# A change to a kernel

A Trainium2 kernel in raw Bass. Each change is traced through the code before it is run; then its result is given, and at the end why.

## The inputs

From the reference program:

~~~python
D_MODEL = 1024
BATCH = 1
SEQ = 512
DEPTH = 2
GRID_W = 64
CTX_LEN = 256
Q_BLOCK = 128
WINDOW = 128
ROPE_BASE = 10000.0
EPS = 1e-6
NEG_INF = -1e30
MLA_HEADS = 8
MLA_NOPE = 64
MLA_ROPE = 32
MLA_V = 64
MLA_Q_RANK = 256
MLA_KV_RANK = 256
GQA_HEADS = 8
GQA_KV_HEADS = 2
GQA_DIM = 64
WIN_HEADS = 8
WIN_KV_HEADS = 2
WIN_DIM = 64
CONV_CH = 512
CONV_K = 3
AB_MIX = MLA_HEADS * MLA_V + GQA_HEADS * GQA_DIM
AB_SPLIT = (MLA_Q_RANK, MLA_KV_RANK, MLA_ROPE,
            GQA_HEADS * GQA_DIM, GQA_KV_HEADS * GQA_DIM, GQA_KV_HEADS * GQA_DIM,
            AB_MIX)
AB_IN = sum(AB_SPLIT)
CD_MIX = WIN_HEADS * WIN_DIM + CONV_CH
CD_SPLIT = (WIN_HEADS * WIN_DIM, WIN_KV_HEADS * WIN_DIM, WIN_KV_HEADS * WIN_DIM,
            CONV_CH, CONV_CH, CONV_CH, CD_MIX)
CD_IN = sum(CD_SPLIT)
PLE_DIM = 256
HEAD_DIM = 128
MIX_WIDTH = D_MODEL
N_HEADS_A = MIX_WIDTH // (2 * HEAD_DIM)
A_QK_DIM = HEAD_DIM // 2
A_V_DIM = HEAD_DIM
N_HEADS_B = MIX_WIDTH // (2 * HEAD_DIM)
QBLK = 128
def setup_inputs(seed=0):
    out = dict(first_inputs(seed))
    for name, value in second_inputs(seed + 1).items():
        if name != "x":
            out[name + "_2"] = value
    return out
def setup_inputs(seed=0):
    import zlib
    import numpy as np
    out = dict(_drawn_inputs(seed))
    spreads = {}
    factors = {'mla_cq_gain': 8.0,
     'mla_ckv_gain': 3.149,
     'mla_q_gain': 8.0,
     'mla_k_gain': 8.0,
     'gqa_q_gain': 8.0,
     'gqa_k_gain': 8.0,
     'win_q_gain': 8.0,
     'win_k_gain': 8.0,
     'win_sink': 8.0,
     'norm_g_2': 5.91,
     'b_forget_2': 8.0,
     'qn_a_2': 8.0,
     'kn_a_2': 8.0,
     'qn_b_2': 8.0,
     'kn_b_2': 8.0,
     'lam_q1_2': 8.0,
     'lam_k1_2': 8.0,
     'lam_q2_2': 2.894,
     'subln_g_2': 8.0,
     'qn_c_2': 8.0,
     'kn_c_2': 8.0}
    for name, (base, spread) in spreads.items():
        noise = np.random.default_rng([zlib.crc32(name.encode()), seed]).standard_normal(out[name].shape)
        drawn = base * np.exp(spread * noise) if base else spread * noise
        out[name] = jnp.asarray(drawn.astype(out[name].dtype))
    for name, factor in factors.items():
        out[name] = (out[name] * factor).astype(out[name].dtype)
    return out
~~~

## The kernel

This version passes the check below. Parts that the changes do not touch are left out, as marked.

~~~python
import math
from contextlib import ExitStack
import numpy as np
import concourse.bass as bass
from concourse import mybir
F32 = mybir.dt.float32
F32R = mybir.dt.float32r
I32 = mybir.dt.int32
ACT = mybir.ActivationFunctionType
ALU = mybir.AluOpType
AX = mybir.AxisListType
P = 128
D = 1024
KT = D // P
NX, NC = 4, 2
NT = NX + NC
XT = list(range(NX))
CT = list(range(NX, NT))
ALL = XT + CT
CW = 512
RAW, SPL = 3, 2
# ... lines 22 to 54 left out
    sel = np.zeros((P, 2))
# ... lines 56 to 60 left out
        self.chunks, self.units, self.splits = [], [], 0
    def chunk(self, name, w, tiles, lhs, evac, split=True, form="row", kts=KT, slabs=2):
# ... lines 63 to 71 left out
def build(nc, io, out, known):
# ... lines 73 to 79 left out
    def to(name, key, by=1):
        s = sem(name)
        counts[name] += by
        assert (name, key) not in noted, (name, key)
        noted[name, key] = counts[name]
        return s, by
    def at(name, key):
        if known is None:
            return sem(name), 1
        return sem(name), known[name, key]
    with ctx:
        def sb(name, shape, dt=F32):
            return ctx.enter_context(nc.sbuf_tensor(name, shape, dt))
        def same_place(*tensors):
            sizes, made = [], []
            for group in tensors:
                inner = ExitStack()
                made.append([inner.enter_context(nc.sbuf_tensor(n, s, d)) for n, s, d in group])
                inner.close()
                sizes.append(sum(4 * math.prod(s[1:]) for _, s, _ in group))
            ctx.enter_context(nc.sbuf_tensor(tensors[0][0][0] + "_place", [P, max(sizes) // 4], F32))
            return [t for group in made for t in group]
        ident = sb("ident", [P, P])
# ... lines 103 to 107 left out
        mod_b = sb("mod_b", [P, 2, 24])
        modc = sb("modc", [P, 2, 24, 2])
# ... lines 110 to 116 left out
        sel = sb("sel", [P, 2])
        silu_pad = sb("silu_pad", [P, KT, 32])
# ... lines 119 to 128 left out
        row_ssq = sb("row_ssq", [P, 2, 8])
        row_rstd = sb("row_rstd", [P, 8])
# ... lines 131 to 138 left out
        ang, turns, mod_row = same_place([("ang", [P, NX, 24], F32), ("turns", [P, NX, 24], F32)], [("mod_row", [P, P], F32)])
        rx = sb("rx", [P, NT, D])
        rz = sb("rz", [P, NT, D])
        gate = sb("gate", [P, 2, D])
# ... lines 143 to 151 stand in the diff
            [("kTg", [P, 2, NT * P], F32R), ("qTl", [P, 2, NT * P], F32R), ("kTl", [P, 2, NT * P], F32R)],
            [("beside_hi", [P, KT, NT * P], F32), ("k_beside", [P, KT, NT * P], F32)],
            [("kTw", [P, KT, NT * P], F32R)])
# ... lines 155 to 170 stand in the diff
        colb, colc = buf6, buf3
        colh = cq[:, :, :].rearrange("p t n -> p (t n)")[:, 0:NX * CW].rearrange("p (c n) -> p c n", c=NX)
        colz = rz[:, 0:NX, CW:D]
        psum = ctx.enter_context(nc.psum_tensor("psum", [P, 8, 512], F32))
        psum_flat = psum[:, :, :].rearrange("p b n -> p (b n)")
        tri, ones = gate[:, 1, 0:P], gate[:, 1, P:2 * P]
        def raw_of(u):
            s_, w_ = u["id"] % RAW, u["chunk"]["width"]
# ... lines 179 to 202 left out
        ST = {}
        def stage(name, items):
            ST[name] = [plan.chunk(f"{name}{i}" if len(items) < 10 else f"{name}_{i}", *it[0], **it[1]) for i, it in enumerate(items)]
        def mod_stage(name, parts):
            stage(name, [((io["mod_w"][i][:, m * P:(m + 1) * P], [0], "silu_c", ("dve", "mod")),
# ... lines 208 to 215 stand in the diff
        wuq, wukv = io["mla_w_uq"][0], io["mla_w_ukv"][0]
        stage("up", [proj(wuq[:, 0:384], ALL, "cT0", ("act", "mq0"), kts=2), proj(wuq[:, 384:768], ALL, "cT0", ("act", "mq1"), kts=2),
                     proj(wukv[:, 0:512], ALL, "cT2", ("act", "mkv0"), kts=2), proj(wukv[:, 512:1024], ALL, "cT2", ("act", "mkv1"), kts=2)])
        mod_stage("modb", [(0, m) for m in range(16, 24)] + [(1, m) for m in range(24)])
        stage("out1", [proj(wout1[:, a:a + 512], tiles, "hT", ("dve", f"res{a // 512}")) for tiles in (XT, CT) for a in (0, 512)])
# ... lines 221 to 248 left out
                    first_bank += len(c["tiles"])
# ... lines 250 to 252 left out
        for u in plan.units:
# ... lines 254 to 256 left out
            s_ = min(range(slots), key=lambda i: -1 if latest[i] is None else latest[i]["split"])
# ... lines 258 to 280 left out
        def modulation_of(i, k, t):
            s_ = int(t in CT)
# ... lines 283 to 298 left out
        turns_at = {
# ... lines 300 to 304 left out
            ("out3", 1, 2): [("g3", 0, 2)], ("out3", 1, 3): [("g3", 2, 4)],
            ("sig3", 0, 1): [("g3", 4, 6)], ("sig3", 0, 2): [("g3", 6, 8)],
            ("in4", 0, -1): [("h4", 0, 4)], ("in4", 0, 1): [("h4", 4, 6)], ("in4", 0, 2): [("h4", 6, 8)],
            ("out4", 0, 3): [("p4", 0, 2)],
# ... lines 309 to 315 stand in the diff
            turns_at["out1", 0, u] = [("m1", 2 * u + 2, 2 * u + 4, XT)]
            turns_at["out1", 1, u] = [("m1", 2 * u + 2, 2 * u + 4, CT)]
        del turns_at["in2", 0, 2]
# ... lines 319 to 329 left out
        def groups_of(name, k0, k1, tiles=None):
            return [(k, g) for k in range(k0, k1) for g in turn[name]["groups"] if tiles is None or g == tiles]
# ... lines 332 to 334 left out
        for name in turn:
            for k in range(turn[name]["slabs"]):
                n_ = len(turn[name]["groups"])
                early = any(where[2] == -1 and item[0] == name and item[1] <= k < item[2]
                            for where, items in turns_at.items() for item in items)
                for i, g in enumerate(turn[name]["groups"]):
# ... lines 341 to 347 stand in the diff
        def units_of(name):
            if name in ("gqa", "mla"):
                return [(h, t) for h in range(8) for t in (0, 4, 1, 5, 2, 3)]
# ... lines 351 to 432 left out
        def preps_of(name):
            out_, d = [], (P if name in STACKED else DK[name])
            qT, kT, _, _ = temps(name)
# ... lines 436 to 469 left out
        def parts_of(name, p_):
            key, _, _, tiles, dst, d = p_
# ... lines 472 to 482 left out
            return ("heads_copied_v" if p_[0] in [q_[0] for q_ in prep_times(name)[-1]] else "heads_copied", (name, p_[0]))
        BEFORE = {"gqa": {("up", 2): (0, 2), ("up", 3): (2, 4)}, "win": {("in2", 5): (0, 2), ("in2", 6): (2, 3)},
                  "diff": {("in3", 7): (0, 1), ("in3", 8): (1, 2)}, "odd": {("in4", 6): (0, 1), ("in4", 7): (1, 2)}}
# ... lines 486 to 491 stand in the diff
            return [(name, p_) for name, where in BEFORE.items() if place in where
                    for p_ in prep_times(name)[-1][slice(*where[place])]]
        def next_heads(name, j):
# ... lines 495 to 527 left out
        def rope_parts(kind, view, t):
            if kind == "grid64":
                v = view.rearrange("p h (b s x) -> p h b s x", b=2, s=2)
                c_, s_ = grid64[:, 0, t], grid64[:, 1, t]
            elif kind == "grid32":
                v = view[:, :, 64:96].rearrange("p h (b s x) -> p h b s x", b=2, s=2)
                c_, s_ = grid32[:, 0, t], grid32[:, 1, t]
            else:
# ... lines 536 to 539 left out
                s_ = sin2[:, t, a:a + half_].unsqueeze(1)
# ... lines 541 to 544 left out
        def evac_of(cname, t):
            return ("evac_" + CHUNK_OF[cname]["evac"][0], (cname, t))
        def last_unit(name, h):
            return max(j for j, (a, _) in enumerate(units_of(name)) if a == h)
# ... lines 549 to 555 stand in the diff
                kind, h = ("mla", 2 * k + 1) if k < 4 else ("gqa", 2 * (k - 4) + 1)
                return [("mixed", (kind, last_unit(kind, h)))]
            if name == "m2":
                return [("mixed", ("win", last_unit("win", 2 * k + 1)))]
# ... lines 560 to 574 left out
        def ahead_of(name):
            return [u for c in ST[name] for u in c["units"]][:SPL]
# ... lines 577 to 591 left out
        def _(eng):
            def load(dst, src, name, key):
                few = name in ("load_small", "load_c")
                eng.dma_start(dst, src, allow_slow_non_contiguous=few).then_inc(*to(name, key, 16))
            def weights(u):
                c, s = u["chunk"], u["id"] % RAW
                if u["id"] >= RAW:
                    before = plan.units[u["id"] - RAW]
                    if before["split"] is None:
                        eng.wait_ge(*at("unit_used", before["id"]))
                    else:
                        eng.wait_ge(*at("split_lo", before["id"]))
                src = c["w"][u["k0"] * P:(u["k0"] + u["slabs"]) * P, :].rearrange("(k p) n -> p k n", p=P)
                load(raw_of(u), src, f"load_w{s}", u["id"])
# ... lines 606 to 610 left out
            load(cvec[0:8, :], io["c"][0].rearrange("(k p) -> k p", p=P), "load_c", 0)
            load(cvec[8:16, :], io["c_ctx"].rearrange("(k p) -> k p", p=P), "load_c", 1)
            load(ident[:, :], io["k_ident"], "load_c", 2)
# ... lines 614 to 625 stand in the diff
                      (bias_causal[:, :], io["k_bias_causal"]), (bias_window[:, :], io["k_bias_window"]),
                      (freq[:, :], io["k_freq"][0].partition_broadcast(P)),
                      (pos_i[:, :], io["positions_2"][0].rearrange("(t p) -> p t", p=P)),
                      (gain_c[:, 0, :], io["norm_g_2"][0].rearrange("(k p) -> p k", p=P)),
                      (gain_c[:, 1, :], io["norm_g_2"][1].rearrange("(k p) -> p k", p=P)),
# ... lines 631 to 638 stand in the diff
            for c in ST["in1"][1:]:
                for u in c["units"]:
                    weights(u)
# ... lines 642 to 650 left out
            for t in CT:
                eng.wait_ge(*at(*summed("out1", t, 1)))
# ... lines 653 to 680 left out
        def _(eng):
            reader = {}
            def bank_free(b):
                if b in reader:
                    eng.wait_ge(*at(*reader[b]))
            def turn_group(name, k, g):
                b = bank_of[name, k, g[0]]
                for w_ in dict.fromkeys(w_ for t in g for w_ in turn_ready(name, t, k)):
                    eng.wait_ge(*at(*w_))
                bank_free(b)
                for n_, t in enumerate(g):
                    mm = eng.transpose(psum[:, b, n_ * P:(n_ + 1) * P], turn[name]["rows"](t, k), ident[:, :])
                mm.then_inc(*to("turned", (name, k, g[0])))
                reader[b] = ("turn_lo", (name, k, g[0]))
            def product(c, operand_ready, groups_beside):
                hi, lo, slab0 = lhs_of[c["lhs"]]
                w = c["width"]
                for i, u in enumerate(c["units"]):
# ... lines 699 to 701 left out
                    groups, n_tiles = groups_beside(i), len(c["tiles"])
                    for n_, t in enumerate(c["tiles"]):
# ... lines 704 to 707 left out
                        for k in range(2):
# ... lines 709 to 720 left out
                            mm = eng.matmul(dst, a[1], ww[0], start=False, stop=last_)
                        if end:
                            reader[b] = evac_of(c["name"], t)
# ... lines 724 to 729 stand in the diff
                known_slabs = set()
                def operand_ready(slab, tiles):
                    if name == "out2" and slab == 4 and slab not in known_slabs:
                        known_slabs.add(slab)
                        eng.wait_ge(*at("conv", ("lo", 3)))
                    for k in (slab, slab + 1):
                        for g in turn[operand[name]]["groups"]:
                            if (k, g[0]) in known_slabs or (name == "out2" and k >= 4) or not set(g) & set(tiles):
                                continue
                            known_slabs.add((k, g[0]))
                            eng.wait_ge(*at("turn_lo", (operand[name], k, g[0])))
                def groups_at(ci, i):
                    return [(item[0], k, g) for item in turns_at.get((name, ci, i), []) for k, g in groups_of(*item)]
                for ci, c in enumerate(ST[name]):
                    for group in groups_at(ci, -1) if name != "in1" else ():
                        turn_group(*group)
# ... lines 746 to 766 stand in the diff
                bank_free(b)
                w_ = raw_of(u)
                for k in range(KT):
                    q = 32 * (k % 4)
                    mm = eng.matmul(psum[q:q + 32, b, 0:P], silu_pad[:, k, :], w_[:, k, :], start=k < 4, stop=k >= 4)
                mm.then_inc(*to("unit_used", u["id"]))
                reader[b] = ("mod_rows", c["name"])
            def turn_modulation(c):
# ... lines 775 to 777 left out
                eng.matmul(psum[:, b, 0:2], mod_row[:, :], sel[:, :], start=True, stop=True).then_inc(*to("mod_turned", c["name"]))
                reader[b] = evac_of(c["name"], 0)
            def spread_gate(i, s, j):
                eng.wait_ge(*at("evac_dve", (last_of_mod[i]["name"], 0)))
                bank_free(7)
                for k in range(4):
                    col = modc[:, i, 16 + 4 * j + k, s:s + 1].broadcast_to([P, P])
                    mm = eng.matmul(psum[:, 7, k * P:(k + 1) * P], col, ident[:, :], start=True, stop=True)
                mm.then_inc(*to("spread", (i, s, j)))
                reader[7] = ("spread_copied", (i, s, j))
            def keep_clock(n_):
                bank_free(6)
                for _ in range(n_):
                    mm = eng.transpose(psum[:, 6, 0:P], ident[:, :], ident[:, :])
                kept[0] += 1
                mm.then_inc(*to("clock_kept", kept[0]))
            kept = [0]
            def running_sums():
# ... lines 796 to 800 left out
                mm = eng.matmul(psum[:, 7, 16:32], ones, gates, start=True, stop=True)
# ... lines 802 to 811 left out
            def prep(name, p_):
                key, _, rows, tiles, _, d = p_
# ... lines 814 to 821 left out
                for n_, t in enumerate(tiles):
                    mm = eng.transpose(psum[0:m_, b, n_ * P:(n_ + 1) * P], rows(t), ident[:, :])
                mm.then_inc(*to("heads_turned", (name, key)))
                reader[b] = copied(name, p_)
            def attention(name):
# ... lines 827 to 835 left out
                for j in range(n_units + lag + 1):
                    if j < n_units:
# ... lines 838 to 862 left out
                        for a, b, c0 in spans:
# ... lines 864 to 867 left out
                            elif name in PARTED:
                                eng.matmul(dst, q_, ks(a, b), start=True, stop=False)
                                eng.matmul(dst, q_, kTl[0:dk, h % 2, a:b], start=False, stop=False)
                                mm = eng.matmul(dst, qTl[0:dk, h % 2, t * P:(t + 1) * P], ks(a, b), start=False, stop=True)
                            else:
                                mm = eng.matmul(dst, q_, ks(a, b), start=True, stop=name != "fox")
                            if name == "fox":
                                mm = eng.matmul(dst, fq[:, h % 2, t * P:(t + 1) * P], fk[:, h % 2, a:b], start=False, stop=True)
# ... lines 876 to 885 left out
                    if lag <= j < n_units + lag:
# ... lines 887 to 890 left out
                        for b0, b1, bk in ((0, nb0, 4), (nb0, nb, 5)):
# ... lines 892 to 894 left out
                            for b in range(b0, b1):
                                mm = eng.transpose(psum[:, bk, (b - b0) * P:(b - b0 + 1) * P], pr[:, i % 2, b * P:(b + 1) * P], ident[:, :])
                            mm.then_inc(*to("probs_turned", (name, i, int(b0 > 0))))
                            reader[bk] = ("probs_a" if b0 == 0 else "probs_b", (name, i))
                    if lag < j:
# ... lines 900 to 906 left out
                        for n_, b in enumerate(bl):
                            mm = eng.matmul(psum[:, 6, 0:dv], prT[:, i % 2, n_ * P:(n_ + 1) * P], v_rows(name, h, b),
                                            start=n_ == 0, stop=n_ == len(bl) - 1)
                        mm.then_inc(*to("product_v", (name, i)))
# ... lines 911 to 920 left out
            eng.wait_ge(*at("load_c", 3))
            eng.transpose(psum[:, 6, 0:48], mod_b_rows, ident[0:48, 0:48]).then_inc(*to("mod_b_turned", 0))
            eng.wait_ge(*at("silu_c", 0))
# ... lines 924 to 930 stand in the diff
            attention("mla")
            products("out1")
            products("in2")
# ... lines 934 to 947 left out
        def _(eng):
            def split_hi(u):
                w = u["chunk"]["width"]
                eng.wait_ge(*at(f"load_w{u['id'] % RAW}", u["id"]))
                before = slot_before(u)
                if before is not None:
                    eng.wait_ge(*at("product", before))
                eng.activation(hi_of(u)[:, :, 0:w], wraw[:, u["id"] % RAW, :, 0:w], ACT.Copy).then_inc(*to("split_hi", u["id"]))
# ... lines 956 to 979 left out
            def evacuate(c, t, n_):
                b, w, kind = c["banks"][n_], c["width"], c["evac"][1]
                eng.wait_ge(*at("product", (c["name"], t)))
                src, scale = psum[:, b, 0:w], 1.0
                if c["name"][:3] in ("in3", "in4"):
                    scale = row_rstd[:, t:t + 1]
# ... lines 986 to 995 left out
                for n2, (a, b2, dst, fn) in enumerate(parts):
                    key = (c["name"], t) if n2 == len(parts) - 1 else (c["name"], t, n2)
                    eng.activation(dst, src[:, a:b2], fn, scale=scale).then_inc(*to("evac_act", key))
            def ahead(name):
                for u in ahead_of(name):
                    split_hi(u)
            def turn_hi(name, k0, k1, tiles=None):
                tr = turn[name]
                hi, _, s0 = tr["dst"]
                for k, g in groups_of(name, k0, k1, tiles):
                    b = bank_of[name, k, g[0]]
                    if "affine" in tr:
                        eng.wait_ge(*at("turn_affine", (name, k, g[0])))
                    else:
                        eng.wait_ge(*at("turned", (name, k, g[0])))
                    scale = gain_c[:, tr["gain"], k:k + 1] if "gain" in tr else 1.0
                    eng.activation(hi[:, s0 + k, g[0] * P:(g[-1] + 1) * P], psum[:, b, 0:len(g) * P], ACT.Copy, scale=scale)\
                       .then_inc(*to("turn_hi", (name, k, g[0])))
            def products(*names, beside=None, then=None):
                done = ahead_of(names[0])
                flat = [(name, i, n_, u) for name in names for i, c in enumerate(ST[name]) for n_, u in enumerate(c["units"])]
                def evacuations(c):
                    if c["evac"][0] == "act":
# ... lines 1019 to 1024 stand in the diff
                    if u not in done:
                        split_hi(u)
                    if m > 0:
# ... lines 1028 to 1034 stand in the diff
                            prep(*what)
                    if beside is not None:
                        beside((name, i, n_))
                if then is not None:
# ... lines 1039 to 1041 left out
            def prep(name, p_):
                key, _, _, tiles, dst, d = p_
# ... lines 1044 to 1049 left out
            def square_rows(tag, tiles, halves=(0, 1)):
                for j in halves:
                    for t in tiles:
                        for w_ in rows_ready[tag](t, j):
                            eng.wait_ge(*at(*w_))
                        eng.activation(rz[:, t, j * CW:(j + 1) * CW], rx[:, t, j * CW:(j + 1) * CW], ACT.Square,
                                       accum_out=row_ssq[:, j, t:t + 1]).then_inc(*to("row_squares", (tag, j, t)))
            def attention(name):
# ... lines 1058 to 1060 left out
                for j in range(len(units) + lag):
# ... lines 1062 to 1102 left out
                    if name == "win" and r == 5 and 0 <= c < NX:
                        eng.wait_ge(*at("convolved", c))
                        eng.activation(hTh[:, 4 + c, 0:CW], colb[:, c, :], ACT.Copy).then_inc(*to("conv_hi", c))
            def mod_rows(c):
# ... lines 1107 to 1110 left out
                eng.activation(mod_row[:, :], psum[:, c["banks"][0], 0:P], ACT.Copy).then_inc(*to("mod_rows", c["name"]))
            def spread(i, s_, j):
                if (i, j) == (1, 0):
                    for j2 in range(2):
                        eng.wait_ge(*at("evac_dve", (f"out1{j2}", XT[-1])))
                eng.wait_ge(*at("spread", (i, s_, j)))
                eng.activation(gate[:, s_, j * CW:(j + 1) * CW], psum[:, 7, :], ACT.Copy).then_inc(*to("spread_copied", (i, s_, j)))
            eng.wait_ge(*at("load_c", 3))
            eng.activation(silu_tmp, cvec, ACT.Silu).then_inc(*to("silu_c", 0))
            eng.wait_ge(*at("mod_b_turned", 0))
            eng.activation(mod_b[:, :, :].rearrange("p i k -> p (i k)"), psum[:, 6, 0:48], ACT.Copy).then_inc(*to("mod_b_copied", 0))
# ... lines 1122 to 1131 stand in the diff
            loads = [0]
            def tables(where):
                if where == ("up", 2, 0):
                    exp_table()
# ... lines 1136 to 1138 left out
                eng.activation(sin2[:, :, :], turns[:, :, :], ACT.Sin).then_inc(*to("sin", 0))
# ... lines 1140 to 1154 left out
            def log_gates(where):
                if where == ("in3", 0, 3):
                    square_rows("3", XT)
                if where == ("in3", 7, 2):
                    eng.wait_ge(*at("vector", ("fabs",)))
                    eng.activation(fexp[:, :, :], fexp[:, :, :], ACT.Exp, scale=-1.0).then_inc(*to("f_exp", 0))
# ... lines 1161 to 1171 left out
        def _(eng):
            last = [None]
            def note(name, key):
                last[0] = (name, key)
                return to(name, key)
            def after_last():
                if last[0] is not None:
                    eng.wait_ge(*at(*last[0]))
            step = [0]
            def small():
                step[0] += 1
                return note("vector", ("step", step[0]))
            def first_guess(y, x):
                eng.tensor_scalar(y.bitcast(I32), x.bitcast(I32), -0.5, float(0x5F3759DF), ALU.mult, ALU.add).then_inc(*small())
            def refine(y, x, n_, name=None):
                t_ = newton[:, 0:n_]
# ... lines 1188 to 1199 left out
            def norm_stats(name, tiles):
                view, h, d, _, _, _ = norms[name]
# ... lines 1202 to 1213 left out
            def norm_scale(name, t, i):
                view, h, d, g, _, _ = norms[name]
# ... lines 1216 to 1223 left out
            def norm_rope(name, t):
                view, h, d, _, _, kind = norms[name]
                if kind is None or t not in XT:
                    return
                x1, x2, c_, s_ = rope_parts(kind, view(t), t)
                _, _, nb, hf = x1.shape
# ... lines 1230 to 1241 left out
                eng.tensor_tensor(x2, x2, t2, ALU.add).then_inc(*note("vector", ("normed", name, t)))
            def norm(name, *tiles):
                tiles = tiles or norms[name][4]
                norm_stats(name, tiles)
                for i, t in enumerate(tiles):
                    norm_scale(name, t, i)
# ... lines 1248 to 1254 stand in the diff
                eng.tensor_scalar(row_ssq[:, 0, a:b], row_ssq[:, 0, a:b], 1.0 / D, EPS, ALU.mult, ALU.add).then_inc(*small())
                inverse_root(row_rstd[:, a:b], row_ssq[:, 0, a:b], b - a, ("row_rstd", tag if a == 0 else tag + "c"))
            def scaled_rows(tag, tiles):
                after_last()
                for t in tiles:
                    eng.tensor_scalar(rz[:, t, :], rx[:, t, :], row_rstd[:, t:t + 1], None, ALU.mult)\
                       .then_inc(*note("vector", ("rows", tag, t)))
            def turn_lo(name, k0, k1, tiles=None):
                tr = turn[name]
                hi, lo, s0 = tr["dst"]
                todo = groups_of(name, k0, k1, tiles)
                def affine(k, g):
                    b = bank_of[name, k, g[0]]
                    eng.wait_ge(*at("turned", (name, k, g[0])))
                    sc, sh = tr["affine"](k, g[0])
                    part = psum[:, b, 0:len(g) * P]
                    eng.tensor_scalar(part, part, sc, sh, ALU.mult, ALU.add).then_inc(*note("turn_affine", (name, k, g[0])))
                if "affine" in tr:
                    after_last()
                    affine(*todo[0])
                for n_, (k, g) in enumerate(todo):
                    b = bank_of[name, k, g[0]]
                    if "affine" in tr and n_ + 1 < len(todo):
                        affine(*todo[n_ + 1])
                    cols = slice(g[0] * P, (g[-1] + 1) * P)
                    eng.wait_ge(*at("turn_hi", (name, k, g[0])))
                    out_, x, h_ = lo[:, s0 + k, cols], psum[:, b, 0:len(g) * P], f32(hi[:, s0 + k, cols])
                    if "gain" in tr:
                        eng.scalar_tensor_tensor(out=out_, in0=x, scalar=gain_c[:, tr["gain"], k:k + 1], in1=h_,
                                                 op0=ALU.mult, op1=ALU.subtract).then_inc(*note("turn_lo", (name, k, g[0])))
                    else:
                        eng.tensor_tensor(out_, x, h_, ALU.subtract).then_inc(*note("turn_lo", (name, k, g[0])))
# ... lines 1287 to 1314 left out
            def products(name, ci=None):
                for i, c in enumerate(ST[name]):
                    if ci is not None and i != ci:
                        continue
                    for u in range(-1, len(c["units"])):
                        for tr in turns_at.get((name, i, u), []):
                            turn_lo(*tr)
                    if c["evac"][0] == "dve":
                        for m, t in enumerate(c["tiles"]):
                            evacuate(c, t, m)
# ... lines 1325 to 1354 left out
            def attention(name, beside=lambda j: None):
# ... lines 1356 to 1361 left out
                for j in range(len(units) + lag + 1):
# ... lines 1363 to 1388 left out
                    if lag < j:
# ... lines 1390 to 1400 left out
                        if name == "diff":
                            dst = buf6[:, t, (h // 2) * P:(h // 2 + 1) * P]
                            if h % 2 == 0:
                                eng.tensor_scalar(dst, o, ri, None, ALU.mult).then_inc(*note("mixed", (name, i)))
                            else:
                                eng.scalar_tensor_tensor(out=dst, in0=o, scalar=ri, in1=dst, op0=ALU.mult, op1=ALU.add)\
                                   .then_inc(*note("mixed", (name, i)))
                        else:
                            c0 = {"gqa": 512 + h * 64, "mla": h * 64, "win": h * 64, "fox": 512 + h * P, "odd": h * P}[name]
                            dst = rz[:, t, c0:c0 + DV[name]]
                            eng.scalar_tensor_tensor(out=dst, in0=o, scalar=ri, in1=dst, op0=ALU.mult, op1=ALU.mult)\
                               .then_inc(*note("mixed", (name, i)))
# ... lines 1413 to 1415 left out
                    for what in next_heads(name, j):
                        first_head(*what)
                    beside(j)
# ... lines 1419 to 1432 stand in the diff
            for t in XT:
                eng.tensor_scalar(ang[:, t, :], freq[:, :], pos_f[:, t:t + 1], None, ALU.mult).then_inc(*small())
            after_last()
            eng.tensor_scalar(turns[:, :, :], ang[:, :, :], 1.0 / (2 * math.pi), MAGIC, ALU.mult, ALU.add).then_inc(*small())
            after_last()
            eng.tensor_scalar(turns[:, :, :], turns[:, :, :], MAGIC, None, ALU.subtract).then_inc(*small())
            for part in TWO_PI_PARTS:
                after_last()
                eng.scalar_tensor_tensor(out=ang[:, :, :], in0=turns[:, :, :], scalar=-part, in1=ang[:, :, :],
                                         op0=ALU.mult, op1=ALU.add).then_inc(*small())
            lim = float(np.nextafter(np.float32(math.pi), np.float32(0)))
            after_last()
            eng.tensor_scalar(turns[:, :, :], ang[:, :, :], lim, -lim, ALU.min, ALU.max).then_inc(*small())
            after_last()
            eng.tensor_scalar(ang[:, :, :], ang[:, :, :], math.pi / 2, None, ALU.add).then_inc(*small())
# ... lines 1448 to 1450 left out
            eng.tensor_tensor(ang[:, :, :], ang[:, :, :], cos2[:, :, :], ALU.add).then_inc(*small())
            after_last()
            eng.tensor_scalar(ang[:, :, :], ang[:, :, :], lim, -lim, ALU.min, ALU.max).then_inc(*note("vector", ("cos_arg",)))
            for i in range(2):
                after_last()
                eng.tensor_tensor_reduce(squares[:, 0:64], lamv[:, 2 * i, :], lamv[:, 2 * i + 1, :], 1.0, 0.0, ALU.mult, ALU.add,
                                         lam2[:, i:i + 1]).then_inc(*note("vector", ("lam2", i)))
# ... lines 1458 to 1482 left out
            def reduce_heads(n_, t):
                _, h, d, _, _, _ = norms[n_]
# ... lines 1485 to 1582 left out
            def ahead(name):
                for u in ahead_of(name):
                    split_lo(u)
            last = [None]
            def note(name, key):
                last[0] = (name, key)
                return to(name, key)
            def after_last():
                if last[0] is not None:
                    eng.wait_ge(*at(*last[0]))
            step = [0]
            def small():
                step[0] += 1
                return note("gpsimd", ("step", step[0]))
# ... lines 1597 to 1673 left out
                for t in c["tiles"][::2]:
# ... lines 1675 to 1690 left out
            def products(*names, then=()):
                flat = [(name, i, u) for name in names for i, c in enumerate(ST[name]) for u in c["units"]]
                done, sums = ahead_of(names[0]), []
                for m, (name, i, u) in enumerate(flat):
                    if (name, i, u["k0"]) in REPEAT:
                        repeat_keys(REPEAT[name, i, u["k0"]])
                    if u not in done:
                        split_lo(u)
                    while sums and sums[0][0] <= m:
                        add_rows(*sums.pop(0)[1])
                    if u is u["chunk"]["units"][-1] and name in ("out1", "out2", "ple3", "ple4") and sums_on_gpsimd(name, u["chunk"]["tiles"][0], i):
                        sums.append((m + 2, (name, u["chunk"], i)))
                for n_, u in enumerate(then):
                    if n_ == 1:
                        while sums:
                            add_rows(*sums.pop(0)[1])
                    split_lo(u)
                for _, what in sums:
                    add_rows(*what)
# ... lines 1710 to 1740 left out
    for _ in range(2):
        nc = bacc.Bacc("TRN2", target_bir_lowering=False, num_devices=1)
        io = {n: nc.dram_tensor(n + "_in", a.shape, mybir.dt.from_np(a.dtype), kind="ExternalInput").ap()
              for n, a in arrays.items()}
# ... lines 1745 to 1748 left out
~~~

## The check

Each version is built for the chip and then run in the instruction-level simulator with its race detector on. The run must end, and the outputs must be finite and agree with the reference within bounds. A version can fail by a data race, a semaphore race, a deadlock, NaN or inf, wrong values, a read of memory that it has not written, or a refusal by the build. The simulator fills memory that was never written with NaN and refuses most reads of bytes that still belong to an earlier tile.

## Change 1, to the kernel above

~~~diff
--- before.py
+++ after.py
@@ -143,9 +143,8 @@
         squares = sb("squares", [P, 768])
         lamv = squares[:, 64:320].rearrange("p (a n) -> p a n", a=4)
         mod_b_rows, cvec, silu_tmp = squares[0:48, 384:512], squares[0:16, 512:640], squares[0:16, 640:768]
-        hTh, hTl, mod_w0, h2h, buf4, h2l, buf5, cTh, cTl, mla_q, k_twice, kTg, qTl, kTl, _, k_beside, kTw = same_place(
+        hTh, hTl, h2h, buf4, h2l, buf5, cTh, cTl, mla_q, k_twice, kTg, qTl, kTl, _, k_beside, kTw = same_place(
             [("hTh", [P, KT, NT * P], F32R), ("hTl", [P, KT, NT * P], F32R)],
-            [("mod_w0", [P, 6, 2048], F32)],
             [("h2h", [P, KT, CW], F32R), ("buf4", [P, NX, CW], F32), ("h2l", [P, KT, CW], F32R), ("buf5", [P, NX, CW], F32)],
             [("cTh", [P, 4, NT * P], F32R), ("cTl", [P, 4, NT * P], F32R), ("mla_q", [P, NT, 768], F32),
              ("k_twice", [P, NT, 2 * P], F32)],
@@ -155,16 +154,17 @@
         wraw = sb("wraw", [P, RAW, 2, CW])
         whi = sb("whi", [P, SPL, 2, CW], F32R)
         wlo = sb("wlo", [P, SPL, 2, CW], F32R)
-        qTh, kTh, pr1, prT1, qT2, kT2, pr2, prT2, fq, fk, qTs, kTs, mod_w6, whi_third, wlo_third = same_place(
+        qTh, kTh, pr1, prT1, qT2, kT2, pr2, prT2, fq, fk, qTs, kTs, mod_w_even, whi_third, wlo_third = same_place(
             [("qTh", [P, 2, NT * P], F32R), ("kTh", [P, 2, NT * P], F32R)] + [(n_, [P, 2, NT * P], F32) for n_ in ("pr1", "prT1")],
             [(n_, [P, 2, NX * P], F32) for n_ in ("qT2", "kT2", "pr2", "prT2")] + [("fq", [2, 2, CW], F32), ("fk", [2, 2, CW], F32)],
             [(n_, [P, 2, NT * P], F32R) for n_ in ("qTs", "kTs")],
-            [("mod_w6", [P, 2, 2048], F32)],
+            [("mod_w_even", [P, KT, CW], F32)],
             [("whi_third", [P, 2, CW], F32R), ("wlo_third", [P, 2, CW], F32R)])
-        cq, gq, kr, buf0, buf1, buf2, pTh, pTl = same_place(
+        cq, gq, kr, buf0, buf1, buf2, pTh, pTl, mod_w_odd = same_place(
             [("cq", [P, NT, CW], F32), ("gq", [P, NT, 768], F32), ("kr", [P, NT, 32], F32)],
             [("buf0", [P, NX, CW], F32), ("buf1", [P, NX, CW], F32), ("buf2", [P, NX, CW], F32)],
-            [("pTh", [P, 2, CW], F32R), ("pTl", [P, 2, CW], F32R)])
+            [("pTh", [P, 2, CW], F32R), ("pTl", [P, 2, CW], F32R)],
+            [("mod_w_odd", [P, KT, CW], F32)])
         mla_k = rx[:, :, :].rearrange("p t n -> p (t n)")[:, 0:NT * 768].rearrange("p (t n) -> p t n", t=NT)
         buf3 = rx[:, NX:NT, :].rearrange("p a b -> p (a b)").rearrange("p (t n) -> p t n", t=NX)
         buf6 = rz[:, NX:NT, :].rearrange("p a b -> p (a b)").rearrange("p (t n) -> p t n", t=NX)
@@ -208,8 +208,8 @@
                           dict(split=False, slabs=KT)) for i, m in parts])
             for c, (i, m) in zip(ST[name], parts):
                 c["layer"], c["tile"], c["banks"] = i, m, [7]
-        def mod_w(k):
-            return mod_w0[:, k, :] if k < 6 else mod_w6[:, k - 6, :]
+        def mod_w(piece):
+            return (mod_w_even, mod_w_odd)[piece % 2]
         def proj(w, tiles, lhs, evac, **k):
             return (w, tiles, lhs, evac), k
         stage("in1", [proj(win1[:, a:b], ALL, "hT", ("act", (a, b))) for a, b in ((0, 512), (512, 1024), (1024, 1536), (1536, 2048), (2048, 2336))])
@@ -309,7 +309,11 @@
             ("out4", 1, 2): [("g4", 0, 2)], ("out4", 1, 3): [("g4", 2, 4)],
             ("sig4", 0, 1): [("g4", 4, 6)], ("sig4", 0, 2): [("g4", 6, 8)],
         }
-        for name, t_ in (("in1", "h1"), ("out1", "m1"), ("in2", "h2"), ("out3", "m3"), ("out4", "m4")):
+        turns_at["in1", 0, -1] = [("h1", 0, 2, XT)]
+        turns_at["in1", 0, 0] = [("h1", 0, 2, CT), ("h1", 2, 4, XT), ("h1", 2, 4, CT)]
+        for u in range(1, 3):
+            turns_at["in1", 0, u] = [("h1", 2 * u + 2, 2 * u + 4, XT), ("h1", 2 * u + 2, 2 * u + 4, CT)]
+        for name, t_ in (("out1", "m1"), ("in2", "h2"), ("out3", "m3"), ("out4", "m4")):
             for u in range(-1 if t_[0] == "h" else 0, 3):
                 turns_at[name, 0, u] = [(t_, 2 * u + 2, 2 * u + 4, XT) if t_ == "h2" else (t_, 2 * u + 2, 2 * u + 4)]
         for u in range(3):
@@ -341,7 +345,7 @@
                     if name[0] == "m" and k < 2:
                         bank_of[name, k, g[0]] = 7
                         continue
-                    if name == "h2":
+                    if name in ("h1", "h2"):
                         bank_of[name, k, g[0]] = 6 + k % 2
                         continue
                     bank_of[name, k, g[0]] = (6, 7, 4, 5)[(k * n_ + i) % 4] if early else 6 + (k * n_ + i) % 2
@@ -486,6 +490,7 @@
         LEADS = {("mla", 40): ("out1", 0), ("mla", 43): ("out1", 1), ("win", 2): ("out2", 0), ("win", 3): ("out2", 1),
                  ("fox", 2): ("out3", 0), ("fox", 3): ("out3", 1), ("odd", 2): ("out4", 0), ("odd", 3): ("out4", 1)}
         BEHIND = {"gqa": "mla", "diff": "fox"}
+        FIRST_PIECES = {("in1", 0, 1): 2, ("in1", 0, 2): 3}
         SQUARES = {("out1", 1, 2): (XT, (0,)), ("out1", 2, 2): (XT, (1,))}
         REPEAT = {("up", 2, 0): "gqa", ("in2", 4, 0): "win"}
         def first_heads(place):
@@ -549,7 +554,7 @@
         def turn_ready(name, t, k):
             half_ = k // 4
             if name in ("h1", "h2"):
-                return [("vector", ("rows", name[1], t))]
+                return [("rows_act" if (name, t) == ("h1", XT[-1]) else "vector", ("rows", name[1], t))]
             if name == "c":
                 return [("vector", ("normed", "cq" if k < 2 else "ckv", t))]
             if name == "m1":
@@ -614,12 +619,23 @@
             load(mod_b_rows, io["mod_b"].rearrange("i (k p) -> (i k) p", p=P), "load_c", 3)
             x_ = io["x"][0].rearrange("(t p) n -> p t n", p=P)
             ctx_ = io["ctx"][0].rearrange("(t p) n -> p t n", p=P)
+            load(sel[:, :], io["k_sel"], "load_sel", 0)
+            def modulation_piece(p):
+                if p >= 2:
+                    eng.wait_ge(*at("first_mod", p - 2))
+                w_ = io["mod_w"][0][:, 0:2 * D].rearrange("(k p) (s n) -> p k s n", p=P, s=2)
+                for h in range(2):
+                    for s_ in range(2):
+                        load(mod_w(p)[:, 4 * h:4 * h + 4, s_ * 2 * P:(s_ + 1) * 2 * P],
+                             w_[:, 4 * h:4 * h + 4, s_, 2 * p * P:(2 * p + 2) * P], f"load_m{p}{h}", s_)
+            first_units = ST["in1"][0]["units"]
+            modulation_piece(0)
             load(rx[:, 0:2, :], x_[:, 0:2, :], "load_x0", 0)
             load(rx[:, 2:4, :], x_[:, 2:4, :], "load_x2", 0)
             load(rx[:, NX:NT, :], ctx_, "load_x4", 0)
-            for k in range(KT):
-                load(mod_w(k), io["mod_w"][0][k * P:(k + 1) * P, 0:2048], f"load_m{k}", 0)
-            load(sel[:, :], io["k_sel"], "load_sel", 0)
+            for p in range(1, 4):
+                weights(first_units[p - 1])
+                modulation_piece(p)
             small = [(gain(n_), io[n_][0].partition_broadcast(P)) for n_ in gain_at if n_ not in ("qn_c_2", "kn_c_2")]
             small += [(grid64[:, :, :, :, :].rearrange("p a b c d -> p (a b c d)"), io["k_grid64"]),
                       (grid32[:, :, :, :, :].rearrange("p a b c d -> p (a b c d)"), io["k_grid32"]),
@@ -631,8 +647,7 @@
                       (conv_w[:, :, :], io["conv_w"][0].rearrange("j (c p) -> p j c", p=P)),
                       (sink[:, :], io["win_sink"][0].partition_broadcast(P))]
             small += [(lamv[:, i, :], io[n_][0].partition_broadcast(P)) for i, n_ in enumerate(("lam_q1_2", "lam_k1_2", "lam_q2_2", "lam_k2_2"))]
-            for u in ST["in1"][0]["units"]:
-                weights(u)
+            weights(first_units[3])
             for i, (dst, src) in enumerate(small):
                 load(dst, src, "load_small", i)
             nsmall[0] = len(small)
@@ -724,6 +739,9 @@
                             mm.then_inc(*to("product", (c["name"], t)))
                         elif n_ == n_tiles - 1:
                             mm.then_inc(*to("product", ("unit", u["id"])))
+                        if c is ST["in1"][0]:
+                            beside_first(i, n_)
+                            continue
                         for group in groups[n_:n_ + 1] if n_ < n_tiles - 1 else groups[n_:]:
                             turn_group(*group)
             def products(name):
@@ -746,21 +764,35 @@
                     for what in first_heads((name, ci)):
                         prep(*what)
                     product(c, operand_ready, lambda i, ci=ci: groups_at(ci, i))
-            def first_modulation():
+            def first_modulation(p):
+                b = 4 if p < 2 else 7
+                bank_free(b)
                 for k in range(KT):
-                    if k == KT - 1:
-                        for group in groups_of("h1", 0, 2):
-                            turn_group("h1", *group)
-                    eng.wait_ge(*at(f"load_m{k}", 0))
+                    if k % 4 == 0:
+                        eng.wait_ge(*at(f"load_m{p}{k // 4}", 1))
                     for m in range(4):
-                        mm = eng.matmul(psum[32 * m:32 * m + 32, 0, :], silu_pad[:, k, :], mod_w(k)[:, m * CW:(m + 1) * CW],
+                        mm = eng.matmul(psum[32 * m:32 * m + 32, b, 0:P], silu_pad[:, k, :], mod_w(p)[:, k, m * P:(m + 1) * P],
                                         start=k == 0, stop=k == KT - 1)
-                mm.then_inc(*to("first_mod", 0))
-                eng.wait_ge(*at("first_rows", 0))
-                for f in range(4):
-                    mm = eng.transpose(psum[:, 1, f * P:(f + 1) * P], gate[:, 0, f * P:(f + 1) * P], ident[:, :])
-                mm.then_inc(*to("first_turned", 0))
-                reader[0], reader[1] = ("first_rows", 0), ("first_modc", 0)
+                mm.then_inc(*to("first_mod", p))
+                reader[b] = ("first_rows", p)
+            def turn_first(p):
+                b = 5 if p < 2 else 6
+                eng.wait_ge(*at("first_rows", p))
+                bank_free(b)
+                eng.transpose(psum[:, b, 0:P], gate[:, 0, p * P:(p + 1) * P], ident[:, :]).then_inc(*to("first_turned", p))
+                reader[b] = ("first_modc", p)
+            def beside_first(i, n_):
+                turns = [("h1", k, g) for item in turns_at.get(("in1", 0, i), []) for k, g in groups_of(*item)]
+                if i == 0:
+                    places = {1: turns[0:1], 2: turns[1:2], 3: turns[2:3], 4: turns[3:4], 5: turns[4:]}
+                else:
+                    places = {2: turns[0:1], 3: turns[1:2], 4: turns[2:3], 5: turns[3:4]}
+                    if n_ == 0 and i < 3:
+                        first_modulation(i + 1)
+                    if n_ == 1 and i < 3:
+                        turn_first(i + 1)
+                for group in places.get(n_, ()):
+                    turn_group(*group)
             def modulation_unit(c):
                 b, u = c["banks"][0], c["units"][0]
                 eng.wait_ge(*at(f"load_w{u['id'] % RAW}", u["id"]))
@@ -924,7 +956,12 @@
             eng.transpose(psum[:, 7, 0:16], silu_tmp, ident[0:16, 0:16]).then_inc(*to("c_turned", 0))
             reader[6], reader[7] = ("mod_b_copied", 0), ("c_copied", 0)
             eng.wait_ge(*at("c_copied", 0))
-            first_modulation()
+            first_modulation(0)
+            turn_first(0)
+            for group in groups_of("h1", 0, 2, XT):
+                turn_group("h1", *group)
+            first_modulation(1)
+            turn_first(1)
             products("in1")
             products("up")
             attention("gqa")
@@ -1019,6 +1056,8 @@
                         for m, t in enumerate(c["tiles"]):
                             evacuate(c, t, m)
                 def turns(*where):
+                    if where in FIRST_PIECES:
+                        first_rows(FIRST_PIECES[where])
                     for tr in turns_at.get(where, []):
                         turn_hi(*tr)
                 for m, (name, i, n_, u) in enumerate(flat):
@@ -1028,7 +1067,7 @@
                         turns(*flat[m - 1][:3])
                         if n_ == 0:
                             evacuations(flat[m - 1][3]["chunk"])
-                    if i == n_ == 0:
+                    if i == n_ == 0 and name != "in1":
                         turns(name, 0, -1)
                     if n_ == 0:
                         for what in first_heads((name, i)):
@@ -1122,10 +1161,19 @@
             eng.wait_ge(*at("silu_zero", 0))
             eng.wait_ge(*at("c_turned", 0))
             eng.activation(silu_pad[:, :, 0:2], psum[:, 7, 0:16].rearrange("p (s k) -> p k s", s=2), ACT.Copy).then_inc(*to("c_copied", 0))
-            square_rows("1", ALL, (0, 1))
-            eng.wait_ge(*at("first_mod", 0))
-            eng.activation(gate[:, 0, 0:CW], psum[:, 0, :], ACT.Copy).then_inc(*to("first_rows", 0))
-            ahead("in1")
+            def first_rows(p):
+                eng.wait_ge(*at("first_mod", p))
+                eng.activation(gate[:, 0, p * P:(p + 1) * P], psum[:, 4 if p < 2 else 7, 0:P], ACT.Copy).then_inc(*to("first_rows", p))
+            first_rows(0)
+            square_rows("1", XT, (0,))
+            eng.wait_ge(*at("vector", ("row_rstd", "1")))
+            eng.activation(rz[:, XT[-1], :], rx[:, XT[-1], :], ACT.Copy, scale=row_rstd[:, XT[-1]:XT[-1] + 1])\
+               .then_inc(*to("rows_act", ("rows", "1", XT[-1])))
+            split_hi(ahead_of("in1")[0])
+            square_rows("1", CT, (0,))
+            turn_hi("h1", 0, 2, XT)
+            first_rows(1)
+            split_hi(ahead_of("in1")[1])
             def exp_table():
                 loads[0] += 1
                 eng.activation(esink[:, :], sink[:, 0:4], ACT.Exp).then_inc(*to("exp_table", loads[0]))
@@ -1248,7 +1296,7 @@
                     norm_rope(name, t)
             def row_stats(tag, tiles):
                 a, b = tiles[0], tiles[-1] + 1
-                eng.wait_ge(*at("row_squares", (tag, 1, b - 1)))
+                eng.wait_ge(*at("row_squares", (tag, 0 if tag == "1" else 1, b - 1)))
                 after_last()
                 eng.tensor_tensor(row_ssq[:, 0, a:b], row_ssq[:, 0, a:b], row_ssq[:, 1, a:b], ALU.add).then_inc(*small())
                 after_last()
@@ -1419,14 +1467,33 @@
             eng.wait_ge(*at("mod_b_copied", 0))
             for i in range(2):
                 eng.tensor_scalar(mod_b[:, i, 8:16], mod_b[:, i, 8:16], 1.0, None, ALU.add).then_inc(*small())
-            row_stats("1", ALL)
-            scaled_rows("1", ALL)
-            eng.wait_ge(*at("first_turned", 0))
-            eng.tensor_tensor(modc[:, 0, 0:16, :].rearrange("p (m f) s -> p m f s", m=4),
-                              psum[:, 1, :].rearrange("p (f m r) -> p m f r", f=4, m=4)[:, :, :, 0:2],
-                              mod_b[:, 0, 0:16].rearrange("p (m f) -> p m f", m=4).unsqueeze(3).broadcast_to([P, 4, 4, 2]),
-                              ALU.add).then_inc(*note("first_modc", 0))
-            products("in1", 0)
+            def second_halves(tiles):
+                for t in tiles:
+                    eng.wait_ge(*at(f"load_x{t // 2 * 2}", 0))
+                    after_last()
+                    x = rx[:, t, CW:D]
+                    eng.tensor_tensor_reduce(rz[:, t, CW:D], x, x, 1.0, 0.0, ALU.mult, ALU.add, row_ssq[:, 1, t:t + 1]).then_inc(*small())
+            def first_columns(p):
+                eng.wait_ge(*at("first_turned", p))
+                after_last()
+                eng.tensor_tensor(modc[:, 0, 0:16, :].rearrange("p (s k) r -> p s k r", s=2)[:, :, 2 * p:2 * p + 2, :],
+                                  psum[:, 5 if p < 2 else 6, 0:P].rearrange("p (s i r) -> p s i r", s=2, i=2)[:, :, :, 0:2],
+                                  mod_b[:, 0, 0:16].rearrange("p (s k) -> p s k", s=2)[:, :, 2 * p:2 * p + 2].unsqueeze(3).broadcast_to([P, 2, 2, 2]),
+                                  ALU.add).then_inc(*note("first_modc", p))
+            first_columns(0)
+            second_halves(XT)
+            row_stats("1", XT)
+            scaled_rows("1", XT[:-1])
+            second_halves(CT)
+            turn_lo("h1", 0, 2, XT)
+            first_columns(1)
+            row_stats("1", CT)
+            scaled_rows("1", CT)
+            for u in range(3):
+                if u > 0:
+                    first_columns(u + 1)
+                for tr in turns_at["in1", 0, u]:
+                    turn_lo(*tr)
             eng.wait_ge(*at("load_small", nsmall[0] - 1))
             eng.tensor_copy(pos_f[:, :], pos_i[:, :]).then_inc(*small())
             after_last()
~~~

### Trace

1. Hunks in order.
 - SBUF places: `mod_w0` and `mod_w6` go. `mod_w_even` [P,8,512] joins the `qTh` place and `mod_w_odd` [P,8,512] joins the `cq` place.
 - `mod_w(piece)` selects by parity.
 - `turns_at` for in1 gets separate XT and CT items; the h1 banks become 6 + k%2.
 - `FIRST_PIECES` is new; `turn_ready` sends h1 tile 3 to `rows_act`.
 - Sync: four modulation pieces on `load_m{p}{h}`, interleaved with the first weights; `load_sel` moves forward.
 - PE: `beside_first`, `first_modulation(p)` in bank 4 or 7, `turn_first(p)` in bank 5 or 6.
 - ACT: `first_rows(p)`, half the squares, one scaled row, new order.
 - DVE: `second_halves`, `first_columns(p)`, new order. `row_stats` waits on half 0 for tag "1".

2. Space. `mod_w_even` is 8*512*4 = 16384 bytes; its place already holds 4*2*768*4 = 24576. `mod_w_odd` is 16384 beside 12288 + 18432 + 768 = 31488. hTh plus hTl is 49152, equal to the old `mod_w0`. No place grows.

3. Do the piece columns reach the right modulation? The source view `(s n)` takes columns s*1024 + 256p to +256. The destination `s_*2*P` makes m = 0,1 shift tiles 2p, 2p+1 and m = 2,3 scale tiles 2p, 2p+1. Each m writes one 32-partition quadrant. After the transpose, column 32m+r holds row r of m, and `"p (s i r)"` with `[:, :, :, 0:2]` takes both streams into `[:, :, 2p:2p+2, :]`. For p=3 these are tiles 6 and 7. The bias has shape [P,2,2,2] too. The values agree with the old map.

4. Are the weight buffers safely reused? Each `load_m{p}{h}` receives two DMAs, 32 in total, and PE waits for key 1, which is 32, so only both completions satisfy it. Piece 2 overwrites the even buffer after `eng.wait_ge(*at("first_mod", p - 2))`, and the increment sits on the last matmul of piece 0. The Trainium skill says matmuls complete in program order, so all reads are over. Piece 3 waits for piece 1 likewise.

5. Does a cq or gq evacuation overwrite `mod_w_odd` early? `first_modulation(3)` is issued at unit 2, n_=0. Chunk 0 tile 0 completes only in unit 3, and ACT waits for that product. ACT has also passed `first_rows(3)`. This closes.
 For the even place, `whi_third` could matter if in1 had three split slots; the `slots` lines are left out. With two slots, unit 2 waits for unit 0's product and never touches that place. Nothing printed shows in1 using the third slot, but this remains the main unseen point.

6. Row statistics. ACT squares columns 0:512 of rz and sums into `row_ssq[:, 0, t]`; DVE writes columns 512:1024 and `row_ssq[:, 1, t]`. DVE waits `load_x0`, `load_x2`, `load_x4` for tile pairs 0-1, 2-3, 4-5. The operand form of `tensor_tensor_reduce` matches the lamv call. `row_stats("1", XT)` waits for square (1,0,3) and then `after_last()`, so both halves are complete. CT uses tiles 4 and 5, disjoint columns, and waits (1,0,5).

7. Is tile 3's scaled row ordered? ACT waits `("row_rstd", "1")`, the name `row_stats` passes when a == 0. That event follows DVE's writes of rz[3,512:] and of the statistic, and follows ACT's own squares. Of the XT rows DVE scales only `XT[:-1]`, so there is no double writer. PE takes `rows_act` for tile 3 and vector events for the others.

8. Start-up order. PE issues piece 0 in bank 4, turns it in bank 5 after `first_rows(0)`, then XT k0 in bank 6 and k1 in bank 7. DVE runs `first_columns(0)`, XT halves, rows, CT halves, then affines k0 and k1. ACT runs `first_rows(0)`, squares, tile 3, unit 0's split, CT squares, `turn_hi`, `first_rows(1)`. Affine k0 needs `turned`, whose rows all precede; `turn_hi` needs that affine; `turn_lo` needs `turn_hi`. `first_rows(1)` follows `turn_hi`, and PE's piece 1 is already issued by then. `first_columns(1)` closes last. No cycle.

9. Unit 0. The list is CT k0, CT k1, XT k2, XT k3, CT k2, CT k3, at n_ = 1,2,3,4,5,5, in banks 6,7,6,7,6,7. Tile 4's product needs CT k0 and k1, turned at n_=1 and 2. CT k2 in bank 6 needs `turn_lo` XT k2; DVE first does affine XT k3, already turned at n_=4. CT k3 needs `turn_lo` XT k3, which then follows. ACT handles the same six in order at m=1.

10. Unit 1. At n_=0 bank 7 waits for `turn_lo` CT k3. At n_=1 `turn_first(2)` waits `first_rows(2)`; ACT reaches it at m=2 after unit 2's split. That split needs unit 2's weights, queued after piece 2, and with two slots unit 0's product, already done. Bank 6 is released by CT k2. XT k4 waits `first_modc` 2, XT k5 waits `first_rows` 2, CT k4 waits XT k4, CT k5 waits XT k5. Nothing circular.

11. Unit 2. `first_rows(3)` follows `split_hi` of unit 3 on ACT. That needs unit 3's load, which waits `split_lo` of unit 0 and is queued after piece 3 but before the small loads. Piece 3 needs only `first_mod` 1. Unit 1's product is complete before PE enters unit 2. The last groups are XT k6, k7, CT k6, k7 at n_=2 to 5. The chain ends.

12. Could DVE read modc stale? `first_columns(1)` is followed by `row_stats` with `after_last()`. `first_columns(2)` and (3) are followed by `turn_lo`, which begins with `after_last()`. Each `first_columns` itself starts with that wait. The first mod_b increments are covered too.

13. PSUM banks 4 and 5 return to chunk 0's tiles through `reader[4]` and `reader[5]`, set to `first_rows` 1 and `first_modc` 1; the bank wait in `product` is in left-out lines, and the old code gave banks 0 and 1 back the same way through `reader`. ACT and DVE share banks 6 and 7 only through the affine, hi, lo chain. Removed DVE `products("in1", 0)` also evacuated, but that chunk's evacuation is "act", and items -1 to 2 are all issued by hand. ACT skips its -1 turn and does it before.

14. Finding: no printed line gives a fault. The riskiest access is piece 2 or 3 written over a buffer PE has read, closed by `eng.wait_ge(*at("first_mod", p - 2))`. The residual risk lies in left-out lines: split slots, or a wait on a removed key. The forecast is a pass.

Verdict before the run: it passes the check (chance of passing: 82 in 100).

### Result

The version passed the check. It also gave the right result on a Trainium2 chip.

## Why change 1 passed

A near version failed with a data race:

~~~text
RaceCondition: Single-core race (core 0)
READ(mod_b) without proper synchronization with prior op WRITE(mod_b) which is DVE instruction #1, but this READ is only synchronized with DVE instructions through #0.
Prior Instruction I-14288 : DVE TensorScalarPtr wait:S[mod_b_copied]>=1 out=[dt.float32@mod_b_set+8:[[48, 128], [1, 8]]] in=[dt.float32@mod_b_set+8:[[48, 128], [1, 8]], 1] op0=AluOpType.add reverse0=False op1=AluOpType.bypass reverse1=False apply_transpose=False is_tensor_scalar_addr=False is_scalar_tensor_tensor=False is_tensor_tensor_scan=False negate_second_output=False  update:S[vector]++1
[cut]
~~~

From that version to this one:

~~~diff
--- before.py
+++ after.py
@@ -1476,4 +1476,5 @@
             def first_columns(p):
                 eng.wait_ge(*at("first_turned", p))
+                after_last()
                 eng.tensor_tensor(modc[:, 0, 0:16, :].rearrange("p (s k) r -> p s k r", s=2)[:, :, 2 * p:2 * p + 2, :],
                                   psum[:, 5 if p < 2 else 6, 0:P].rearrange("p (s i r) -> p s i r", s=2, i=2)[:, :, :, 0:2],
~~~

The place most easily broken is the first DVE read of `mod_b`. DVE writes `mod_b[:, i, 8:16]` twice, each with `small()`, and `first_columns(0)` now follows at once. Its operand `mod_b[:, 0, 0:16]`, split by `s=2` and cut to `2 * p:2 * p + 2`, includes columns 8 and 9, which the i=0 write raises by 1.0. The `first_turned` wait orders PE and the copies, not DVE's own writes. `after_last()` does: it waits for the second step on `vector`, a count that includes the first.

The near version differs only by lacking that line. Its message names the write I-14288, output `mod_b_set+8` with 8 columns, and a READ synchronized only "through #0". The read's instruction is cut, but the added line stands in `first_columns` alone, and `first_columns(0)` is its only call before any other `after_last()`, so that call is the read.

In the kernel before the change the sum into `modc` had no such wait of its own; the `after_last()` in `row_stats("1", ALL)` and `scaled_rows("1", ALL)` stood between. The change moved the read ahead of them.

The message reports the missing synchronization, and the Trainium skill's VectorE page gives the rule: the DRAIN does not make a same-engine read after write safe, and a semaphore does. What the near version would do on a chip is not run.

The trace in hindsight. The forecast was right. Step 12 decided it: "The first mod_b increments are covered too" holds through `after_last()`, though step 14 ranked the piece buffers as riskier.

Step 6, "ACT squares columns 0:512 of rz", is false as worded: it squares those columns of `rx` and writes the squares to `rz`. Step 8, "PE's piece 1 is already issued by then", is false: `turn_hi` waits on the affine, and nothing there waits for `load_m1`. Step 11, "Unit 1's product is complete before PE enters unit 2", is false: it is issued; the slot wait on `product` orders completion. Step 13, "share banks 6 and 7 only through the affine, hi, lo chain", is false: for p of 2 and 3 `first_rows` reads bank 7 and `first_columns` bank 6, guarded by `reader`.

Steps 5, 10 and 11 rested on left-out slot lines, 13 on the left-out bank wait; the pass settles those doubts for this version.

To carry over. When a reordering moves a VectorE read ahead of instructions whose waits also covered an earlier VectorE write of the same bytes, check that the read has its own wait on that write.
